# A change to a kernel

A Trainium2 kernel in raw Bass. Each change is traced through the code before it is run; then its result is given, and at the end why.

## The inputs

From the reference program:

~~~python
D_MODEL = 2048
BATCH = 1
SEQ = 256
DEPTH = 1
DEC_BATCH = 8
DEC_SEQ = 16
PAST_LEN = 128
CHUNK = 64
Q_BLOCK = 128
N_DIFF_HEADS = D_MODEL // 256
DIFF_QK_DIM = 64
DIFF_V_DIM = 2 * DIFF_QK_DIM
N_SB_HEADS = D_MODEL // 256
SB_HEAD_DIM = 128
DIFF_QK_COLS = N_DIFF_HEADS * 2 * DIFF_QK_DIM
DIFF_WIDTH = N_DIFF_HEADS * DIFF_V_DIM
SB_WIDTH = N_SB_HEADS * SB_HEAD_DIM
MIX_WIDTH = DIFF_WIDTH + SB_WIDTH
IN_SPLITS = (DIFF_QK_COLS, 2 * DIFF_QK_COLS, 2 * DIFF_QK_COLS + DIFF_WIDTH,
             2 * DIFF_QK_COLS + DIFF_WIDTH + SB_WIDTH,
             2 * DIFF_QK_COLS + DIFF_WIDTH + 2 * SB_WIDTH)
IN_COLS = 2 * DIFF_QK_COLS + DIFF_WIDTH + 3 * SB_WIDTH
PEER_HEADS = 8
PEER_N_KEYS = 128
PEER_EXPERTS = PEER_N_KEYS * PEER_N_KEYS
PEER_QUERY_DIM = 256
PEER_SUBKEY_DIM = PEER_QUERY_DIM // 2
PEER_TOPK = 16
PEER_TOKEN_BLOCK = 128
DEEPNORM_ALPHA = (2.0 * DEPTH) ** 0.25
DEEPNORM_BETA = (8.0 * DEPTH) ** -0.25
LN_EPS = 1e-5
SUBLN_EPS = 1e-5
~~~

The reference program's inputs, by name, type and shape:

~~~text
x_prompt: float32 [1, 256, 2048]
x_sample: float32 [8, 16, 2048]
cache_diff_k: float32 [1, 8, 128, 8, 2, 64]
cache_diff_v: float32 [1, 8, 128, 8, 128]
cache_sb_k: float32 [1, 8, 128, 8, 128]
cache_sb_v: float32 [1, 8, 128, 8, 128]
w_in: float32 [1, 2048, 6144]
w_out: float32 [1, 2048, 2048]
lam_q1: float32 [1, 64]
lam_k1: float32 [1, 64]
lam_q2: float32 [1, 64]
lam_k2: float32 [1, 64]
subln_g: float32 [1, 128]
ln1_g: float32 [1, 2048]
ln1_b: float32 [1, 2048]
ln2_g: float32 [1, 2048]
ln2_b: float32 [1, 2048]
peer_w_q: float32 [1, 2048, 2048]
peer_subkeys: float32 [1, 8, 2, 128, 128]
peer_u: float32 [1, 16384, 2048]
peer_v: float32 [1, 16384, 2048]
~~~

## The kernel

This version passes the check below. Parts that the changes do not touch are left out, as marked.

~~~python
import math
from contextlib import ExitStack
from functools import partial
import concourse.bass as bass
from concourse import mybir
F32 = mybir.dt.float32
F32R = mybir.dt.float32r
I32 = mybir.dt.int32
U32 = mybir.dt.uint32
ALU = mybir.AluOpType
ACT = mybir.ActivationFunctionType
AX_X = mybir.AxisListType.X
P = 128
D = 2048
DT = D // P
NB = 3
T = NB * P
H = 8
STREAMS, FRAMES = 8, 16
# ... lines 20 to 25 left out
KEYS = 128
K = 16
# ... lines 28 to 30 left out
ROW = 2048
UNIT = ROW // 2
UNITS = 12
HIGH_UNITS = 4
# ... lines 35 to 57 stand in the diff
            return ctx.enter_context(nc.sbuf_tensor(name, shape, dt))
        def sem(name):
            return ctx.enter_context(nc.semaphore(name))
        with ExitStack() as rounded:
            arena_r, x1_r, ln_rows_r = (
                rounded.enter_context(nc.sbuf_tensor(name, shape, F32R))
                for name, shape in (("arena_rounded", [P, 12 * ROW]), ("x_high", [P, DT, T]),
                                    ("w_high", [P, HIGH_UNITS, UNIT])))
        arena = sb("arena", [P, 12, ROW])
        x1 = sb("x1", [P, NB, D])
        ln_rows = sb("ln_rows", [P, 2, D])
        flat = arena[:, :, :].rearrange("p s c -> p (s c)")
        xT = flat[:, 0:DT * T].rearrange("p (t n) -> p t n", t=DT)
        squares = flat[:, 0:H * T]
        x1T = [flat[:, 0:ROW].rearrange("p (t n) -> p t n", t=DT),
# ... lines 73 to 81 left out
        w_low = arena_r[:, 6 * ROW:12 * ROW].rearrange("p (u n) -> p u n", u=UNITS)
        w_v_low = arena_r[:, 10 * ROW:12 * ROW].rearrange("p (t n) -> p t n", t=DT)
        cache = sb("cache", [P, 4, STREAMS * P])
        kd_past, ks_past, vd_past, vs_past = (cache[:, i, :].rearrange("p (b n) -> p b n", b=STREAMS)
# ... lines 86 to 92 stand in the diff
            taken[0] += n
            assert taken[0] <= 9728
# ... lines 95 to 110 left out
        rest = cut(2 * LANES * KEYS).rearrange("p (c l k) -> p c l k", c=2, l=LANES)
        sums = cut(2 * LANES * K * K).rearrange("p (c l i j) -> p c l i j", c=2, l=LANES, i=K)
        spare = [cut(ROW), cut(ROW)]
# ... lines 114 to 126 stand in the diff
        mean_mat = sb("mean_mat", [P, P])
        masks = sb("masks", [P, HOT_SLOTS * 256])
# ... lines 129 to 151 left out
        half_top = sb("half_top", [P, 2, LANES, K])
# ... lines 153 to 166 left out
        expert = sb("expert", [P, HEADS, K], U32)
        gate = sb("gate", [P, HEADS, K])
        idx_u = sb("idx_u", [P, 2, K], U32)
        idx_v = sb("idx_v", [P, 2, K], U32)
        dots = sb("dots", [P, 2, K])
        gelu = sb("gelu", [P, 2, K])
        coef = gate
        bank = [ctx.enter_context(nc.psum_tensor(f"bank{i}", [P, 512], F32)) for i in range(8)]
# ... lines 175 to 179 left out
        consts_loaded, rows_loaded, ln_loaded, subkeys_loaded = map(
            sem, ("consts_loaded", "rows_loaded", "ln_loaded", "subkeys_loaded"))
# ... lines 182 to 185 left out
        w_loaded = [sem(f"w_loaded{i}") for i in range(5)]
# ... lines 187 to 191 left out
        scores_read, logits_ready = sem("scores_read"), sem("logits_ready")
        min_ready, probs_ready, inv_ready = sem("min_ready"), sem("probs_ready"), sem("inv_ready")
        half_weights, weights_ready = sem("half_weights"), sem("weights_ready")
        neg_abs_ready, soft_ready, softplus_ready = sem("neg_abs_ready"), sem("soft_ready"), sem("softplus_ready")
        suffix_ready, exponent_ready, sticks_ready = sem("suffix_ready"), sem("exponent_ready"), sem("sticks_ready")
        transposed, wT_copied, values_done, oT_copied = (
            sem("transposed"), sem("wT_copied"), sem("values_done"), sem("oT_copied"))
        squared, meaned, rms_ready, rms_inv, diff_normed = (
            sem("squared"), sem("meaned"), sem("rms_ready"), sem("rms_inv"), sem("diff_normed"))
        def sems(name):
            return [sem(f"{name}_block0"), sem(f"{name}_blocks12")]
# ... lines 203 to 210 stand in the diff
        wo_used, out_projected, residual_ready, stats_ready = map(
            sems, ("wo_used", "out_projected", "residual_ready", "stats_ready"))
        ln1_step, ln1_sd, ln1_scaled, ln1_done = map(sems, ("ln1_step", "ln1_sd", "ln1_scaled", "ln1_done"))
        x1_transposed, x1T_copied = sems("x1_transposed"), sems("x1T_copied")
        query_done = sems("query_done")
        query_copied, key_scored, key_copied = (
            [[sem(f"{name}_group{g}_head{i}") for i in range(2)] for g in range(2)]
            for name in ("query_copied", "key_scored", "key_copied"))
        half_read, topk_step, over_ready, expo_ready, gates_ready = map(
# ... lines 220 to 226 stand in the diff
        ln2_step, ln2_weighted, ln2_sd, ln2_scaled, y_ready, y_stored = (
            sem("ln2_step"), sem("ln2_weighted"), sem("ln2_sd"), sem("ln2_scaled"), sem("y_ready"), sem("y_stored"))
        block = ctx.enter_context(nc.Block())
        LEAD = 1
# ... lines 231 to 234 left out
        def out_banks(n):
            return [bank[2 * (n % 2)], bank[2 * (n % 2) + 1]]
# ... lines 237 to 241 left out
        def _(sp):
# ... lines 243 to 302 left out
            for i in range(16):
                if i < RING:
                    sp.wait_ge(query_done[0], 3 * 4 + i + 1)
                else:
                    sp.wait_ge(wo_used[1], i - RING + 1)
                sp.dma_start(wq_slot[i % RING], w_out[i]).then_inc(ring_loaded[i % RING], 16)
            for i in range(16):
                if i < RING:
                    sp.wait_ge(wo_used[1], 16 - RING + i + 1)
                else:
# ... lines 313 to 346 stand in the diff
        def _(pool):
            n = [0]
# ... lines 349 to 390 left out
            def store_head(h):
# ... lines 392 to 395 left out
                pool.dma_start(v_out[h], v_new).then_inc(stored[2], 16)
            with pool.Fori(0, H) as h:
# ... lines 398 to 458 stand in the diff
                act.sem_inc(s, LEAD)
            def round_x(i):
                tiles = slice(i * DT // X_PARTS, (i + 1) * DT // X_PARTS)
# ... lines 462 to 471 left out
            def copy_qk(h, s):
# ... lines 473 to 475 left out
                src = bank[5 + s % 3][:, 0:T]
# ... lines 477 to 568 left out
            def copy_x1T(grp):
                for i in range(len(GROUPS[grp])):
                    for j in range(4):
                        act.wait_ge(x1_transposed[grp], i * 4 + j + 1)
                        act.activation(x1T[grp][:, 4 * j:4 * j + 4, i * P:(i + 1) * P],
                                       bank[4 + j][:, :].rearrange("p (t n) -> p t n", t=4),
                                       ACT.Copy).then_inc(x1T_copied[grp], 1)
            def copy_query(grp, j, i):
                n = len(GROUPS[grp]) * P
                act.wait_ge(query_done[grp], j * 4 + 2 * i + 2)
                act.activation(queryT[:, i, 0:2 * n], bank[4 + i][:, 0:2 * n], ACT.Copy)\
                   .then_inc(query_copied[grp][i], 1)
# ... lines 581 to 588 stand in the diff
                n = 2 * len(GROUPS[grp])
                act.wait_ge(over_ready[grp], j + 1)
                act.activation(expo[:, 0:n, :], over_max[:, 0:n, :], ACT.Exp).then_inc(expo_ready[grp], 1)
# ... lines 592 to 594 left out
            def copies(j):
# ... lines 596 to 599 left out
            copies(0)
            copies(1)
            gate_numerators(0, 0)
            copies(2)
# ... lines 604 to 614 stand in the diff
                   .then_inc(picks_copied, 1)
            def spread(b, i):
                act.wait_ge(hot_used, b * P + 4 * i + 4)
                src = bank[1 + i % 2][:, :].rearrange("p (n k) -> p n k", n=4)
# ... lines 619 to 674 stand in the diff
            pe.sem_inc(w_high_used, HIGH_UNITS)
            def project_qk(h, s, between={}):
# ... lines 677 to 681 left out
                for t in range(DT):
                    u, at = 2 * s + t // 8, (t % 8) * P
# ... lines 684 to 691 left out
                    mm = pe.matmul(out, high, x_low[:, t, :], start=False, stop=False)
# ... lines 693 to 813 left out
            def project_query(grp, j, i, c, slot):
# ... lines 815 to 817 left out
                for t in range(DT):
                    mm = pe.matmul(bank[4 + i][:, c * n:(c + 1) * n], slot[:, t * P:(t + 1) * P], x1T[grp][:, t, :],
                                   start=(t == 0), stop=(t == DT - 1))
                mm.then_inc(query_done[grp], 1)
            def score_keys(grp, j, i):
                nb = len(GROUPS[grp])
                pe.wait_ge(query_copied[grp][i], j + 1 + LEAD)
                pe.wait_ge(key_copied[grp][i], j + LEAD)
                for c in range(2):
                    for b in range(nb):
                        at = c * nb + b
                        mm = pe.matmul(bank[6 + i][:, at * KEYS:(at + 1) * KEYS], queryT[:, i, at * P:(at + 1) * P],
                                       subkT[:, j * 4 + 2 * i + c, :], start=True, stop=True)
                mm.then_inc(key_scored[grp][i], 1)
            def project_block0(i, between={}):
                chunk, g = OUT_ORDER[i]
                pe.wait_ge(wo_loaded[i % 4], (i // 4) * 16 + 16)
                project_out(0, g, w_slot[i % 4], [bank[5 + chunk % 3]], between)
            def mean_of_squares(j):
                pe.wait_ge(squared, j + 1)
                if j == 5:
                    pe.wait_ge(rms_ready, 1)
                pe.matmul(bank[j % 5][:, :], mean_mat[:, :], squares[:, j * 512:(j + 1) * 512], start=True,
# ... lines 841 to 886 left out
            for j in range(4):
                for i in range(2):
                    for c in range(2):
                        m = j * 4 + 2 * i + c
                        pe.wait_ge(ring_loaded[m % RING], ((16 + m) // RING) * 16 + 16)
                        project_query(1, j, i, c, wq_slot[m % RING])
                for i in range(2):
# ... lines 894 to 904 stand in the diff
                mm.then_inc(picks_turned, 1)
            def place_token(b, n):
                at = b * P + n
                i = at // 4
                if n % 4 == 0 and i >= 2:
                    pe.wait_ge(a_copied, 2 * (i - 1))
                pe.wait_ge(hot_ready, 2 * at + 2)
# ... lines 912 to 931 stand in the diff
        def _(dve):
            for s in half_read:
                dve.sem_inc(s, LEAD)
            dve.sem_inc(u_dotted, U_SLOTS)
            dve.sem_inc(v_added, V_SLOTS)
# ... lines 937 to 1032 left out
            def add_residual(grp, n, banks, groups):
                nb = len(banks)
                for i, out in enumerate(banks):
                    b = GROUPS[grp][i]
                    if i + 1 < nb:
                        dve.wait_ge(out_projected[grp], n * (nb - 1) + i + 1)
                    else:
                        dve.wait_ge(wo_used[grp], groups)
                    dve.scalar_tensor_tensor(out=x1_chunk(b, n), in0=x1_chunk(b, n), scalar=ALPHA, in1=out[:, :],
                                             op0=ALU.mult, op1=ALU.add).then_inc(residual_ready[grp], 1)
                for i in range(nb):
                    b = GROUPS[grp][i]
                    dve.wait_ge(residual_ready[grp], n * nb + i + 1)
                    dve.bn_stats(stats[:, b, n, :], x1_chunk(b, n)).then_inc(stats_ready[grp], 1)
# ... lines 1047 to 1075 left out
            def choose(grp, j, rows=None):
                nb = len(GROUPS[grp])
# ... lines 1078 to 1080 left out
                def ahead(ins):
                    n[0] += 1
                    ins.then_inc(topk_step[grp], 1)
                def settle(fill=True):
                    if rows and fill:
                        rows()
                    wait_apart(dve, "dve", topk_step[grp], j * PER + n[0])
                for i in range(2):
# ... lines 1089 to 1102 stand in the diff
                settle(fill=False)
                for c, lane in halves:
                    ins = dve.max_index(half_idx[:, c, lane, 8:16], half_top[:, c, lane, 8:16], rest[:, c, lane, :])
                    if (c, lane) != halves[-1]:
                        ahead(ins)
                    else:
                        ins.then_inc(half_read[grp], 1)
# ... lines 1110 to 1179 left out
                ahead(dve.tensor_tensor(expo_out[:, 0:nl, :], expo[:, 0:nl, :],
                                        expo_inv[:, 0:nl].rearrange("p (l o) -> p l o", o=1)
                                        .to_broadcast([P, nl, K]), ALU.mult))
                settle()
# ... lines 1184 to 1214 stand in the diff
                    dve.wait_ge(picks_copied, b + 1)
                if at >= HOT_SLOTS:
                    dve.wait_ge(hot_used, at - HOT_SLOTS + 1)
                slot = at % HOT_SLOTS
                dve.tensor_scalar(hot[:, slot, 0, :], iota_row[:, :], by_pick[:, 1, n:n + 1], None, ALU.is_equal)\
# ... lines 1220 to 1243 stand in the diff
                        dve.wait_ge(dense_added, 4 * b + j + 1)
# ... lines 1245 to 1306 stand in the diff
    import concourse.bacc as bacc
    from concourse.bass_utils import run_bass_kernel_spmd
    a = np.asarray
    x = np.concatenate([a(x_sample).reshape(P, D), a(x_prompt).reshape(2 * P, D)])
    w = a(w_in)[0]
    cols = lambda k: w[:, k * 1024:(k + 1) * 1024].reshape(DT, P, H, P).transpose(2, 1, 0, 3)
# ... lines 1313 to 1320 left out
    ins = {
# ... lines 1322 to 1328 left out
        "subln": a(subln_g)[0].reshape(P, 1),
        "ln1": wide(ln1_g, ln1_b), "ln2": wide(ln2_g, ln2_b),
# ... lines 1331 to 1336 stand in the diff
    arrays, args = {}, []
    for name, z in ins.items():
        arrays[name] = np.ascontiguousarray(z)
        args.append(nc.dram_tensor(name, z.shape, F32, kind="ExternalInput").ap())
# ... lines 1341 to 1346 stand in the diff
    kd_new, ks_new = (a(r[n]).reshape(H, P, T).transpose(2, 0, 1) for n in ("kd_out", "ks_out"))
    v_all = a(r["v_out"]).reshape(H, P, NB, 2, P).transpose(2, 1, 3, 0, 4).reshape(T, 2, H, P)
    rows = (kd_new.reshape(T, H, 2, 64), v_all[:, 0], ks_new, v_all[:, 1])
# ... lines 1350 to 1353 left out
~~~

## The check

Each version is built for the chip and then run in the instruction-level simulator with its race detector on. The run must end, and the outputs must be finite and agree with the reference within bounds. A version can fail by a data race, a semaphore race, a deadlock, NaN or inf, wrong values, a read of memory that it has not written, or a refusal by the build. The simulator fills memory that was never written with NaN and refuses most reads of bytes that still belong to an earlier tile. The race detector takes semaphore waits and drains, with what follows from them, as order. Queue order serves between TensorE's matmuls and transposes, except in the row-tile case below; on another engine it does not order a compute instruction's write after an earlier compute instruction's read, whatever the distance. It also counts as data races, when nothing orders them, two engines on one PSUM bank and 32-partition quadrant, reads included; two matmuls from different row tiles of one tiling mode into one bank and quadrant; and two Pool instructions in which different Q7 cores both read or both write the same 16 partitions, the cores being counted from each operand's start partition. A wait on an engine's compute instruction covers its earlier compute instructions. Most reads of SBUF or PSUM bytes last written under another tensor's name are refused, padding included.

## Change 1, to the kernel above

~~~diff
--- before.py
+++ after.py
@@ -35,23 +35,39 @@
 X_PARTS = 4
 U_SLOTS = 4
 V_SLOTS = 2
+V_ROWS = V_SLOTS + U_SLOTS
 RING = 4
+WEIGHT_PIECES = 32
 DENSE = 2
 GROUPS_DENSE = DENSE * 8
 TILES = KEYS
 A_CHUNK = 4
-A_SLOTS = 4
+A_SLOTS = 2
 HOT_SLOTS = 6
 LOW_KEYS = 96
-ADD_BEHIND = K + 4
-V_BEHIND = ADD_BEHIND + V_SLOTS
 HEADS = NB * H
+PLACES = 2 * H
+TOGETHER = H + 2
+LAST_ADDS = 24
+V_ALONE = H * K - LAST_ADDS + V_SLOTS
+HOT_PER_TILE = 12
+HOT_AT = (64, 92)
+S_SLOTS = 3
+S_BANKS = 5
+def group_at(p):
+    return p if p < H else p + H
+def adds_after(i):
+    return (i - TOGETHER * K + 1) * (H * K - LAST_ADDS) // ((PLACES - TOGETHER) * K)
+def tokens_after(b, t):
+    n = (t - HOT_AT[b]) * HOT_PER_TILE
+    return range(max(n, 0), max(min(n + HOT_PER_TILE, P), 0))
 GROUPS = ((0,), (1, 2))
 OUT_ORDER = ((0, 0), (1, 0), (2, 0), (0, 1), (1, 1), (2, 1), (0, 2), (0, 3), (1, 2), (1, 3), (2, 2), (2, 3),
              (3, 0), (3, 1), (3, 2), (3, 3))
 LANES = 4
+LN2_ORDER = (2, 0, 1)
 def build(nc, x_t, x_rows, w_heads, kd_cache, ks_cache, vd_cache, vs_cache, w_out, lam_vecs, subln,
-          ln1, ln2, w_q, subkeys, peer_u, peer_v, y_out, kd_out, ks_out, v_out, a_kept):
+          ln1, ln2, w_q, subkeys, peer_u, peer_v, u_tiles, y_out, kd_out, ks_out, v_out, a_kept, s_kept):
     ctx = ExitStack()
     with ctx:
         def sb(name, shape, dt=F32):
@@ -86,7 +102,9 @@
                                               for i in range(4))
         subkT = cache[:, 0:2, :].rearrange("p a n -> p (a n)").rearrange("p (g k) -> p g k", g=2 * H)
         queryT = cache[:, 2, :].rearrange("p (a n) -> p a n", a=2)
-        key_scores = cache[:, 3, :].rearrange("p (c l k) -> p c l k", c=2, l=LANES)
+        key_scores = [[cache[:, 3, :].rearrange("p (c l k) -> p c l k", c=2, l=LANES)] * 4,
+                      [flat[:, 3 * ROW + j * 1024:3 * ROW + (j + 1) * 1024]
+                       .rearrange("p (c l k) -> p c l k", c=2, l=LANES) for j in range(4)]]
         scratch = sb("scratch", [P, 9728])
         taken = [0]
         def cut(n):
@@ -114,13 +132,24 @@
         residual2 = cut(D)
         picked_keys = cut(2 * GROUPS_DENSE * K).rearrange("p (c g k) -> p c g k", c=2, g=GROUPS_DENSE)
         u_row = w_slot[0:U_SLOTS]
-        v_row = spare
+        v_row = spare + u_row
+        def v_place(j):
+            if j < V_ALONE:
+                return j % V_SLOTS, j // V_SLOTS + 1
+            turn, at = divmod(j - V_ALONE, V_ROWS)
+            if at < U_SLOTS:
+                return V_SLOTS + at, PLACES * K // U_SLOTS + turn + 1
+            return at - U_SLOTS, V_ALONE // V_SLOTS + turn + 1
         wq_slot = w_slot[4:6] + spare
         by_expert = [flat[:, 0:6 * ROW].rearrange("p (i n) -> p i n", n=P),
                      flat[:, 10 * ROW:12 * ROW].rearrange("p (i n) -> p i n", n=P)]
-        by_pick = rest.rearrange("p c l k -> p (c l k)")[:, 0:3 * P].rearrange("p (s n) -> p s n", s=3)
-        a_slot = sums.rearrange("p c l i j -> p (c l i j)").rearrange("p (s t n) -> p s t n", s=A_SLOTS, t=A_CHUNK)
-        v_tile = [ln_rows[:, 0, :], ln_rows[:, 1, :], cache[:, 0:2, :].rearrange("p a n -> p (a n)"),
+        x1T_block1 = spare[0].rearrange("p (t n) -> p t n", t=DT)
+        s_stage = spare[1][:, 0:S_SLOTS * 512].rearrange("p (s n) -> p s n", s=S_SLOTS)
+        by_pick = spare[1][:, S_SLOTS * 512:S_SLOTS * 512 + 3 * P].rearrange("p (s n) -> p s n", s=3)
+        chunks = sums.rearrange("p c l i j -> p (c l i j)").rearrange("p (s t n) -> p s t n", s=2 * A_SLOTS, t=A_CHUNK)
+        a_slot, s_slot = chunks[:, 0:A_SLOTS], chunks[:, A_SLOTS:2 * A_SLOTS]
+        ln2_rows = arena[:, 0:2, :]
+        tile = [ln_rows[:, 0, :], ln_rows[:, 1, :], cache[:, 0:2, :].rearrange("p a n -> p (a n)"),
                   cache[:, 2:4, :].rearrange("p a n -> p (a n)")]
         ident = sb("ident", [P, P])
         iota_row = sb("iota_row", [P, P])
@@ -203,8 +232,10 @@
         wo_loaded = [sem(f"wo_loaded{i}") for i in range(4)]
         wq_loaded = [sem(f"wq_loaded{i}") for i in range(4)]
         ring_loaded = [sem(f"ring_loaded{i}") for i in range(RING)]
-        tile_loaded = [sem(f"tile_loaded{i}") for i in range(RING)]
         a_loaded = [sem(f"a_loaded{i}") for i in range(A_SLOTS)]
+        s_spilled = [sem(f"s_spilled{i}") for i in range(S_SLOTS)]
+        s_loaded = [sem(f"s_loaded{i}") for i in range(A_SLOTS)]
+        x1T_kept, s_ready, s_gated = map(sem, ("x1T_kept", "s_ready", "s_gated"))
         picks_turned, picks_copied, hot_ready, hot_used, a_copied, a_spilled, tile_used = map(
             sem, ("picks_turned", "picks_copied", "hot_ready", "hot_used", "a_copied", "a_spilled", "tile_used"))
         residual2_ready, dense_added = sem("residual2_ready"), sem("dense_added")
@@ -220,7 +251,7 @@
             sems, ("half_read", "topk_step", "over_ready", "expo_ready", "gates_ready"))
         idx_copied = sem("idx_copied")
         u_loaded = [sem(f"u_loaded{i}") for i in range(U_SLOTS)]
-        v_loaded = [sem(f"v_loaded{i}") for i in range(V_SLOTS)]
+        v_loaded = [sem(f"v_loaded{i}") for i in range(V_SLOTS)] + u_loaded
         u_dotted, gelu_ready, coef_ready, v_added = (
             sem("u_dotted"), sem("gelu_ready"), sem("coef_ready"), sem("v_added"))
         ln2_stats = sem("ln2_stats")
@@ -313,34 +344,38 @@
                     sp.wait_ge(query_done[1], i - RING + 1)
                 sp.dma_start(wq_slot[i % RING], w_q[i]).then_inc(ring_loaded[i % RING], 16)
             def load_tile(t):
-                sp.dma_start(v_tile[t % RING], peer_v[t * P:(t + 1) * P, :]).then_inc(tile_loaded[t % RING], 16)
+                src = u_tiles[t] if t < TILES else peer_v[(t - TILES) * P:(t - TILES + 1) * P, :]
+                sp.dma_start(tile[t % RING], src).then_inc(ring_loaded[t % RING], 16)
             def load_a(c):
                 sp.dma_start(a_slot[:, c % A_SLOTS, :, :], a_kept[:, c * A_CHUNK:(c + 1) * A_CHUNK, :])\
                   .then_inc(a_loaded[c % A_SLOTS], 16)
             sp.wait_ge(ln1_done[1], 4 * 2)
             load_tile(0)
             load_tile(1)
-            sp.wait_ge(half_read[1], 4 + LEAD)
+            for i in range(2):
+                sp.wait_ge(key_scored[1][i], 4)
             load_tile(2)
+            sp.wait_ge(half_read[0], 4 + LEAD)
             load_tile(3)
-            sp.wait_ge(a_copied, 2 * P // 4)
-            sp.dma_start(a_kept[:, 0:LOW_KEYS, :], by_expert[0]).then_inc(a_spilled, 16)
-            sp.dma_start(a_kept[:, LOW_KEYS:TILES, :], by_expert[1]).then_inc(a_spilled, 16)
-            sp.wait_ge(gates_ready[1], 4)
-            sp.wait_ge(a_spilled, 32)
-            for c in range(2):
-                load_a(c)
             for t in range(RING, TILES):
                 sp.wait_ge(tile_used, t - RING + 1)
                 load_tile(t)
-                if t % A_CHUNK == 0 and t // A_CHUNK + 1 < TILES // A_CHUNK:
-                    load_a(t // A_CHUNK + 1)
-            sp.wait_ge(tile_used, TILES - 2)
-            sp.dma_start(ln_rows[:, :, :], ln2).then_inc(ln_loaded, 16)
-            for b in range(NB):
+            sp.wait_ge(gates_ready[1], 4)
+            sp.wait_ge(a_spilled, 32)
+            for c in range(A_SLOTS):
+                load_a(c)
+            for t in range(TILES):
+                sp.wait_ge(tile_used, TILES + t - RING + 1)
+                load_tile(TILES + t)
+                c = t // A_CHUNK
+                if t % A_CHUNK == A_CHUNK - 1 and 1 <= c < TILES // A_CHUNK - 1:
+                    load_a(c + 1)
+                if t == 40:
+                    sp.dma_start(ln2_rows, ln2).then_inc(ln_loaded, 16)
+            for n, b in enumerate(LN2_ORDER):
                 for half in range(2):
                     cols = slice(half * D // 2, (half + 1) * D // 2)
-                    sp.wait_ge(y_ready, 4 * b + 2 * half + 2)
+                    sp.wait_ge(y_ready, 4 * n + 2 * half + 2)
                     sp.dma_start(y_out[b][:, cols], last_rows[b][:, cols]).then_inc(y_stored, 16)
             sp.wait_ge(y_stored, 32 * NB)
         @block.gpsimd
@@ -398,61 +433,71 @@
                 store_head(h)
             def gates_of(g):
                 pool.wait_ge(gates_ready[0 if g < H else 1], g % H // 2 + 1)
-            def take_u(g):
+            def take_u(p):
+                g = group_at(p)
                 gates_of(g)
-                if g >= 2:
-                    pool.wait_ge(u_dotted, (g - 1) * K + U_SLOTS)
-                pool.tensor_copy(idx_u[:, g % 2, :], expert[:, g, :]).then_inc(idx_copied, 1)
-            def take_v(g):
-                gates_of(g)
-                if g >= GROUPS_DENSE + 2:
-                    pool.wait_ge(v_added, (g - 1 - GROUPS_DENSE) * K + V_SLOTS)
-                pool.tensor_copy(idx_v[:, g % 2, :], expert[:, g, :]).then_inc(idx_copied, 1)
+                if p >= 2:
+                    pool.wait_ge(u_dotted, (p - 1) * K + U_SLOTS)
+                pool.tensor_copy(idx_u[:, p % 2, :], expert[:, g, :]).then_inc(idx_copied, 1)
+            def take_v(q):
+                gates_of(GROUPS_DENSE + q)
+                if q >= 2:
+                    pool.wait_ge(v_added, (q - 1) * K + V_SLOTS)
+                pool.tensor_copy(idx_v[:, q % 2, :], expert[:, GROUPS_DENSE + q, :]).then_inc(idx_copied, 1)
             def gather_u(i):
-                g, k = i // K, i % K
+                p, k = i // K, i % K
                 pool.wait_ge(u_dotted, i + 1)
                 pool.indirect_dma_start(
                     out=u_row[k % U_SLOTS], out_offset=None, in_=peer_u,
-                    in_offset=bass.IndirectOffsetOnAxis(ap=idx_u[:, g % 2, k:k + 1], axis=0),
+                    in_offset=bass.IndirectOffsetOnAxis(ap=idx_u[:, p % 2, k:k + 1], axis=0),
                 ).then_inc(u_loaded[k % U_SLOTS], 16)
-            def gather_v(i):
-                g, k = GROUPS_DENSE + i // K, i % K
-                pool.wait_ge(v_added, i + 1)
+            def gather_v(j):
+                q, k = j // K, j % K
+                slot = v_place(j)[0]
+                if j < V_ALONE:
+                    pool.wait_ge(v_added, j + 1)
+                elif j < V_ALONE + U_SLOTS:
+                    pool.wait_ge(u_dotted, PLACES * K + j - V_ALONE + 1)
+                else:
+                    pool.wait_ge(v_added, j + 1 - U_SLOTS)
                 pool.indirect_dma_start(
-                    out=v_row[i % V_SLOTS], out_offset=None, in_=peer_v,
-                    in_offset=bass.IndirectOffsetOnAxis(ap=idx_v[:, g % 2, k:k + 1], axis=0),
-                ).then_inc(v_loaded[i % V_SLOTS], 16)
-            copies = 1
+                    out=v_row[slot], out_offset=None, in_=peer_v,
+                    in_offset=bass.IndirectOffsetOnAxis(ap=idx_v[:, q % 2, k:k + 1], axis=0),
+                ).then_inc(v_loaded[slot], 16)
+            copies = [1]
+            def next_u(i):
+                p, k = i // K, i % K
+                if k == 0:
+                    pool.wait_ge(idx_copied, copies[0])
+                gather_u(i)
+                if k == K // 2 and p + 1 < PLACES:
+                    take_u(p + 1)
+                    copies[0] += 1
+            def next_v(j):
+                if j % K == 0:
+                    take_v(j // K)
+                    copies[0] += 1
+                    pool.wait_ge(idx_copied, copies[0])
+                gather_v(j)
             pool.wait_ge(wo_used[0], 4 * 4)
             take_u(0)
-            for i in range(HEADS * K):
-                g, k = i // K, i % K
-                if k == 0:
-                    pool.wait_ge(idx_copied, copies)
-                gather_u(i)
-                if k == K // 2 and g + 1 < HEADS:
-                    take_u(g + 1)
-                    copies += 1
-                if i == GROUPS_DENSE * K:
-                    take_v(GROUPS_DENSE)
-                    copies += 1
-                    pool.wait_ge(query_done[1], 16)
-                    pool.wait_ge(idx_copied, copies)
-                    for j in range(V_SLOTS):
-                        gather_v(j)
-                j = i - GROUPS_DENSE * K - V_BEHIND
-                if j >= V_SLOTS:
-                    if j % K == 0:
-                        take_v(GROUPS_DENSE + j // K)
-                        copies += 1
-                        pool.wait_ge(idx_copied, copies)
-                    gather_v(j)
-            for j in range((HEADS - GROUPS_DENSE) * K - V_BEHIND, (HEADS - GROUPS_DENSE) * K):
-                if j % K == 0:
-                    take_v(GROUPS_DENSE + j // K)
-                    copies += 1
-                    pool.wait_ge(idx_copied, copies)
-                gather_v(j)
+            for i in range(TOGETHER * K + U_SLOTS):
+                next_u(i)
+            pool.wait_ge(tile_used, TILES)
+            for s in range(S_SLOTS):
+                pool.wait_ge(s_spilled[s], len(range(s, TILES // A_CHUNK, S_SLOTS)) * 16)
+            pool.wait_ge(hot_ready, 2 * DENSE * P)
+            for j in range(V_SLOTS):
+                next_v(j)
+            added = 0
+            for i in range(TOGETHER * K, PLACES * K):
+                if i + U_SLOTS < PLACES * K:
+                    next_u(i + U_SLOTS)
+                for j in range(added, adds_after(i)):
+                    next_v(j + V_SLOTS)
+                added = adds_after(i)
+            for j in range(added + V_SLOTS, H * K):
+                next_v(j)
         @block.scalar
         def _(act):
             for s in (oT_copied, sticks_ready, *query_copied[0], *query_copied[1], *key_copied[0], *key_copied[1]):
@@ -581,8 +626,9 @@
             def copy_keys(grp, j, i):
                 nb = len(GROUPS[grp])
                 act.wait_ge(key_scored[grp][i], j + 1)
-                act.wait_ge(half_read[grp], j + LEAD)
-                act.activation(key_scores[:, :, i * nb:(i + 1) * nb, :],
+                if grp == 0:
+                    act.wait_ge(half_read[grp], j + LEAD)
+                act.activation(key_scores[grp][j][:, :, i * nb:(i + 1) * nb, :],
                                bank[6 + i][:, 0:2 * nb * KEYS].rearrange("p (c b k) -> p c b k", c=2, b=nb),
                                ACT.Copy).then_inc(key_copied[grp][i], 1)
             def gate_numerators(grp, j):
@@ -604,11 +650,26 @@
             for i in range(2):
                 copy_query(0, 3, i)
             gate_numerators(0, 1)
-            def activate(g):
-                act.wait_ge(u_dotted, g * K + K + U_SLOTS)
-                if g >= 2:
-                    act.wait_ge(coef_ready, g - 1)
-                act.activation(gelu[:, g % 2, :], dots[:, g % 2, :], ACT.Gelu).then_inc(gelu_ready, 1)
+            def activate(p):
+                act.wait_ge(u_dotted, p * K + K + U_SLOTS)
+                if p >= 2:
+                    act.wait_ge(coef_ready, p - 1)
+                act.activation(gelu[:, p % 2, :], dots[:, p % 2, :], ACT.Gelu).then_inc(gelu_ready, 1)
+            def activate_dense(c):
+                act.wait_ge(tile_used, A_CHUNK * (c + 1))
+                if c >= S_SLOTS:
+                    act.wait_ge(s_spilled[c % S_SLOTS], c // S_SLOTS * 16)
+                act.activation(s_stage[:, c % S_SLOTS, :], bank[3 + c % S_BANKS][:, :], ACT.Gelu).then_inc(s_ready, 1)
+                act.wait_ge(s_ready, c + 1)
+                act.dma_start(s_kept[:, c * A_CHUNK:(c + 1) * A_CHUNK, :],
+                              s_stage[:, c % S_SLOTS, :].rearrange("p (t n) -> p t n", t=A_CHUNK))\
+                   .then_inc(s_spilled[c % S_SLOTS], 16)
+            def load_dense(c):
+                act.wait_ge(s_spilled[c % S_SLOTS], (c // S_SLOTS + 1) * 16)
+                if c >= A_SLOTS:
+                    act.wait_ge(s_gated, c - A_SLOTS + 1)
+                act.dma_start(s_slot[:, c % A_SLOTS, :, :], s_kept[:, c * A_CHUNK:(c + 1) * A_CHUNK, :])\
+                   .then_inc(s_loaded[c % A_SLOTS], 16)
             def copy_picks(b):
                 act.wait_ge(picks_turned, b + 1)
                 act.activation(by_pick, bank[0][:, 0:3 * P].rearrange("p (s n) -> p s n", s=3), ACT.Copy)\
@@ -619,56 +680,73 @@
                 for piece, (lo, hi) in zip(by_expert, ((0, LOW_KEYS), (LOW_KEYS, TILES))):
                     act.activation(piece[:, :, 4 * i:4 * i + 4].rearrange("p k n -> p n k"), src[:, :, lo:hi],
                                    ACT.Copy).then_inc(a_copied, 1)
-            def ln2_scale(b):
-                act.wait_ge(ln2_step, b * 3 + 1)
+            def ln2_scale(n, b):
+                act.wait_ge(ln2_step, n * 3 + 1)
                 act.activation(stdev[:, b:b + 1], moments[:, b, 1:2], ACT.Sqrt, bias=eps[:, :]).then_inc(ln2_sd, 1)
-                act.wait_ge(ln2_step, b * 3 + 3)
+                act.wait_ge(ln2_step, n * 3 + 3)
                 for j in range(4):
                     chunk = last_rows[b][:, j * 512:(j + 1) * 512]
                     act.activation(chunk, chunk, ACT.Identity, scale=rstd[:, b:b + 1], bias=shift[:, b:b + 1])\
                        .then_inc(ln2_scaled, 1)
             activate(0)
+            activate(1)
             for i in range(2):
                 copy_keys(0, 3, i)
-            for g in range(2):
-                gate_numerators(0, g + 2)
-                activate(g + 1)
-            activate(3)
+            gate_numerators(0, 2)
+            activate(2)
             ln1_deviation(1)
             ln1_scale(1)
             copy_x1T(1)
-            activate(4)
             act.wait_ge(ln1_done[1], 4 * 2)
             act.activation(residual2, x1[:, 2, :], ACT.Copy, scale=ALPHA).then_inc(residual2_ready, 1)
+            activate(3)
             def queries(j):
                 for i in range(2):
                     copy_query(1, j, i)
+                if j == 3:
+                    act.wait_ge(x1T_copied[1], 8)
+                    act.activation(x1T_block1, x1T[1][:, :, 0:P], ACT.Copy).then_inc(x1T_kept, 1)
                 for i in range(2):
                     copy_keys(1, j, i)
             queries(0)
-            activate(5)
-            for j in range(3):
-                queries(j + 1)
+            queries(1)
+            gate_numerators(0, 3)
+            activate(4)
+            queries(2)
+            queries(3)
+            dense = 0
+            for j, upto in enumerate((2, 6, 10, HOT_AT[0] // A_CHUNK)):
                 gate_numerators(1, j)
-                activate(6 + j)
-            gate_numerators(1, 3)
-            activate(9)
-            activate(10)
+                activate(5 + j)
+                for c in range(dense, upto):
+                    activate_dense(c)
+                dense = upto
             act.wait_ge(gates_ready[1], 4)
-            copy_picks(0)
-            for g in range(11, 15):
-                for i in range(8):
-                    spread(0, (g - 11) * 8 + i)
-                activate(g)
-            activate(15)
-            copy_picks(1)
-            act.wait_ge(a_spilled, 32)
-            for i in range(P // 4):
-                spread(1, i)
-            for g in range(16, HEADS):
-                activate(g)
-            for b in range(NB):
-                ln2_scale(b)
+            for t in range(HOT_AT[0], TILES):
+                for b in range(DENSE):
+                    if t == HOT_AT[b]:
+                        copy_picks(b)
+                        if b:
+                            activate(TOGETHER - 1)
+                            act.wait_ge(a_spilled, 32)
+                if t % A_CHUNK == A_CHUNK - 1:
+                    activate_dense(t // A_CHUNK)
+                for b in range(DENSE):
+                    for n in tokens_after(b, t):
+                        if n % 4 == 3:
+                            spread(b, n // 4)
+                        if b == 0 and n == P - 1:
+                            act.wait_ge(a_copied, 2 * P // 4)
+                            act.dma_start(a_kept[:, 0:LOW_KEYS, :], by_expert[0]).then_inc(a_spilled, 16)
+                            act.dma_start(a_kept[:, LOW_KEYS:TILES, :], by_expert[1]).then_inc(a_spilled, 16)
+            for c in range(TILES // A_CHUNK):
+                load_dense(c)
+                if c == K + A_SLOTS - 1:
+                    activate(TOGETHER)
+            for p in range(TOGETHER + 1, PLACES):
+                activate(p)
+            for n, b in enumerate(LN2_ORDER):
+                ln2_scale(n, b)
         @block.tensor
         def _(pe):
             pe.sem_inc(transposed, LEAD)
@@ -894,11 +972,12 @@
                     score_keys(1, j, i)
             def turn_picks(b):
                 groups = slice(b * H, (b + 1) * H)
-                pe.wait_ge(coef_ready, (b + 1) * H)
-                if b:
+                if b == 0:
+                    pe.wait_ge(coef_ready, H)
+                    pe.wait_ge(residual_ready[1], 8)
+                else:
+                    pe.wait_ge(gates_ready[1], 4)
                     pe.wait_ge(picks_copied, b)
-                else:
-                    pe.wait_ge(residual_ready[1], 8)
                 for s, picks in enumerate((picked_keys[:, 0, groups, :], picked_keys[:, 1, groups, :],
                                            coef[:, groups, :])):
                     mm = pe.transpose(bank[0][:, s * P:(s + 1) * P], picks.rearrange("p g k -> p (g k)"), ident[:, :])
@@ -912,20 +991,38 @@
                 slot = at % HOT_SLOTS
                 pe.matmul(bank[1 + n // 4 % 2][:, n % 4 * P:(n % 4 + 1) * P], hot[:, slot, 0, :], hot[:, slot, 1, :],
                           start=True, stop=True).then_inc(hot_used, 1)
-            for b in range(DENSE):
-                turn_picks(b)
-                for n in range(P):
-                    place_token(b, n)
+            pe.wait_ge(x1T_kept, 1)
+            for i in range(2):
+                pe.wait_ge(key_copied[1][i], 4 + LEAD)
+            for t in range(TILES):
+                for b in range(DENSE):
+                    if t == HOT_AT[b]:
+                        turn_picks(b)
+                c = t // A_CHUNK
+                pe.wait_ge(ring_loaded[t % RING], (WEIGHT_PIECES + t) // RING * 16 + 16)
+                if t % A_CHUNK == 0 and c >= S_BANKS:
+                    pe.wait_ge(s_ready, c - S_BANKS + 1)
+                for d in range(DT):
+                    mm = pe.matmul(bank[3 + c % S_BANKS][:, t % A_CHUNK * P:(t % A_CHUNK + 1) * P],
+                                   tile[t % RING][:, d * P:(d + 1) * P], x1T_block1[:, d, :], start=(d == 0),
+                                   stop=(d == DT - 1))
+                mm.then_inc(tile_used, 1)
+                for b in range(DENSE):
+                    for n in tokens_after(b, t):
+                        place_token(b, n)
+            pe.wait_ge(s_ready, TILES // A_CHUNK)
             pe.wait_ge(a_copied, 2 * DENSE * P // 4)
             for t in range(TILES):
-                pe.wait_ge(tile_loaded[t % RING], (t // RING) * 16 + 16)
+                at = TILES + t
+                pe.wait_ge(ring_loaded[at % RING], (WEIGHT_PIECES + at) // RING * 16 + 16)
                 c = t // A_CHUNK
                 if t % A_CHUNK == 0:
                     pe.wait_ge(a_loaded[c % A_SLOTS], (c // A_SLOTS) * 16 + 16)
+                    pe.wait_ge(s_gated, c + 1)
                 own = by_expert[0][:, t, :] if t < LOW_KEYS else by_expert[1][:, t - LOW_KEYS, :]
                 for b, coefs in enumerate((a_slot[:, c % A_SLOTS, t % A_CHUNK, :], own)):
                     for j in range(4):
-                        mm = pe.matmul(bank[4 * b + j][:, :], coefs, v_tile[t % RING][:, j * 512:(j + 1) * 512],
+                        mm = pe.matmul(bank[4 * b + j][:, :], coefs, tile[at % RING][:, j * 512:(j + 1) * 512],
                                        start=(t == 0), stop=(t == TILES - 1), skip_group_check=True)
                 mm.then_inc(tile_used, 1)
         @block.vector
@@ -1089,14 +1186,14 @@
                     wait_apart(dve, "dve", key_copied[grp][i], j + 1 + LEAD)
                 halves = [(c, lane) for c in range(2) for lane in range(nl)]
                 for c, lane in halves:
-                    ahead(dve.max(half_top[:, c, lane, 0:8], key_scores[:, c, lane, :]))
+                    ahead(dve.max(half_top[:, c, lane, 0:8], key_scores[grp][j][:, c, lane, :]))
                 settle(fill=False)
                 for c, lane in halves:
-                    ahead(dve.match_replace(rest[:, c, lane, :], half_top[:, c, lane, 0:8], key_scores[:, c, lane, :],
+                    ahead(dve.match_replace(rest[:, c, lane, :], half_top[:, c, lane, 0:8], key_scores[grp][j][:, c, lane, :],
                                             LOW))
                 for c, lane in halves:
                     ahead(dve.max_index(half_idx[:, c, lane, 0:8], half_top[:, c, lane, 0:8],
-                                        key_scores[:, c, lane, :]))
+                                        key_scores[grp][j][:, c, lane, :]))
                 settle(fill=False)
                 for c, lane in halves:
                     ahead(dve.max(half_top[:, c, lane, 8:16], rest[:, c, lane, :]))
@@ -1184,31 +1281,38 @@
                 assert n[0] == PER, n[0]
                 dve.tensor_copy(place(gate), split(expo_out[:, 0:nl, :])).then_inc(gates_ready[grp], 1)
             choose(0, 0)
-            def dot(b, g, k):
-                i = g * K + k
-                if k == 0 and g >= 2:
-                    dve.wait_ge(gelu_ready, g - 1)
+            def dot(i):
+                p, k = i // K, i % K
+                if k == 0 and p >= 2:
+                    dve.wait_ge(gelu_ready, p - 1)
                 slot = k % U_SLOTS
                 dve.wait_ge(u_loaded[slot], (i // U_SLOTS) * 16 + 16)
-                dve.tensor_tensor_reduce(u_row[slot], u_row[slot], x1[:, b, :], 1.0, 0.0, ALU.mult, ALU.add,
-                                         dots[:, g % 2, k:k + 1]).then_inc(u_dotted, 1)
-                if k == 3 and g > 0:
-                    weigh(g - 1)
-            def weigh(g):
+                dve.tensor_tensor_reduce(u_row[slot], u_row[slot], x1[:, 0 if p < H else 2, :], 1.0, 0.0, ALU.mult,
+                                         ALU.add, dots[:, p % 2, k:k + 1]).then_inc(u_dotted, 1)
+                if k == 3 and p > 0:
+                    weigh(p - 1)
+            def weigh(p):
+                g = group_at(p)
                 dve.wait_ge(gates_ready[0 if g < H else 1], g % H // 2 + 1)
-                dve.wait_ge(gelu_ready, g + 1)
-                dve.tensor_tensor(coef[:, g, :], gelu[:, g % 2, :], gate[:, g, :], ALU.mult).then_inc(coef_ready, 1)
-            def dots_of(g, k0=0, k1=K):
+                dve.wait_ge(gelu_ready, p + 1)
+                dve.tensor_tensor(coef[:, g, :], gelu[:, p % 2, :], gate[:, g, :], ALU.mult).then_inc(coef_ready, 1)
+            def dots_of(p, k0=0, k1=K):
                 for k in range(k0, k1):
-                    dot(g // H, g, k)
-            def dots_and_choice(g, grp, j):
+                    dot(p * K + k)
+            def dots_and_choice(p, grp, j):
                 at = [0]
                 def rows(every=False):
                     if at[0] < K:
                         upto = K if every else min(at[0] + 2, K)
-                        dots_of(g, at[0], upto)
+                        dots_of(p, at[0], upto)
                         at[0] = upto
                 choose(grp, j, rows)
+            def gate_dense(c):
+                dve.wait_ge(s_loaded[c % A_SLOTS], (c // A_SLOTS) * 16 + 16)
+                lo = c * A_CHUNK
+                gates = by_expert[0][:, lo:lo + A_CHUNK, :] if lo < LOW_KEYS else \
+                    by_expert[1][:, lo - LOW_KEYS:lo - LOW_KEYS + A_CHUNK, :]
+                dve.tensor_tensor(gates, gates, s_slot[:, c % A_SLOTS, :, :], ALU.mult).then_inc(s_gated, 1)
             def hot_token(b, n):
                 at = b * P + n
                 if n == 0:
@@ -1220,24 +1324,25 @@
                    .then_inc(hot_ready, 1)
                 dve.tensor_scalar(hot[:, slot, 1, :], iota_row[:, :], by_pick[:, 0, n:n + 1], by_pick[:, 2, n:n + 1],
                                   ALU.is_equal, ALU.mult).then_inc(hot_ready, 1)
-            def add_row(i):
-                g, k = GROUPS_DENSE + i // K, i % K
-                if i == 0:
+            def add_row(j):
+                q, k = j // K, j % K
+                if j == 0:
                     dve.wait_ge(residual2_ready, 1)
                 else:
-                    dve.wait_ge(v_added, i + V_SLOTS)
+                    dve.wait_ge(v_added, j + V_SLOTS)
                 if k == 0:
-                    dve.wait_ge(coef_ready, g + 1)
-                dve.wait_ge(v_loaded[i % V_SLOTS], (i // V_SLOTS) * 16 + 16)
-                dve.scalar_tensor_tensor(out=residual2, in0=v_row[i % V_SLOTS], scalar=coef[:, g, k:k + 1],
+                    dve.wait_ge(coef_ready, H + q + 1)
+                slot, fills = v_place(j)
+                dve.wait_ge(v_loaded[slot], fills * 16)
+                dve.scalar_tensor_tensor(out=residual2, in0=v_row[slot], scalar=coef[:, GROUPS_DENSE + q, k:k + 1],
                                          in1=residual2, op0=ALU.mult, op1=ALU.add).then_inc(v_added, 1)
             def add_dense(b):
-                dve.wait_ge(tile_used, TILES)
+                dve.wait_ge(tile_used, 2 * TILES)
                 for j in range(4):
                     dve.scalar_tensor_tensor(out=x1_chunk(b, j), in0=x1_chunk(b, j), scalar=ALPHA,
                                              in1=bank[4 * b + j][:, :], op0=ALU.mult, op1=ALU.add)\
                        .then_inc(dense_added, 1)
-            def ln2(b):
+            def ln2(n, b):
                 rows = last_rows[b]
                 for j in range(4):
                     if b < DENSE:
@@ -1245,62 +1350,63 @@
                     elif j == 0:
                         dve.wait_ge(v_added, H * K + V_SLOTS)
                     dve.bn_stats(stats[:, b, j, :], rows[:, j * 512:(j + 1) * 512]).then_inc(ln2_stats, 1)
-                dve.wait_ge(ln2_stats, 4 * (b + 1))
+                dve.wait_ge(ln2_stats, 4 * (n + 1))
                 dve.bn_aggr(moments[:, b, :], stats[:, b, :, :].rearrange("p n s -> p (n s)")).then_inc(ln2_step, 1)
-                dve.wait_ge(ln2_sd, b + 1)
+                dve.wait_ge(ln2_sd, n + 1)
                 dve.reciprocal(rstd[:, b:b + 1], stdev[:, b:b + 1]).then_inc(ln2_step, 1)
-                dve.wait_ge(ln2_step, b * 3 + 2)
+                dve.wait_ge(ln2_step, n * 3 + 2)
                 dve.scalar_tensor_tensor(out=shift[:, b:b + 1], in0=moments[:, b, 0:1], scalar=-1.0,
                                          in1=rstd[:, b:b + 1], op0=ALU.mult, op1=ALU.mult).then_inc(ln2_step, 1)
                 dve.wait_ge(ln_loaded, 32)
                 for q in range(4):
                     cols = slice(q * 512, (q + 1) * 512)
-                    dve.wait_ge(ln2_scaled, 4 * b + q + 1)
-                    dve.tensor_tensor(rows[:, cols], rows[:, cols], ln_rows[:, 0, cols], ALU.mult)\
+                    dve.wait_ge(ln2_scaled, 4 * n + q + 1)
+                    dve.tensor_tensor(rows[:, cols], rows[:, cols], ln2_rows[:, 0, cols], ALU.mult)\
                        .then_inc(ln2_weighted, 1)
-                    dve.wait_ge(ln2_weighted, 4 * b + q + 1)
-                    dve.tensor_tensor(rows[:, cols], rows[:, cols], ln_rows[:, 1, cols], ALU.add)\
+                    dve.wait_ge(ln2_weighted, 4 * n + q + 1)
+                    dve.tensor_tensor(rows[:, cols], rows[:, cols], ln2_rows[:, 1, cols], ALU.add)\
                        .then_inc(y_ready, 1)
-            for g in range(3):
-                dots_and_choice(g, 0, g + 1)
-                add_residual(1, g, out_banks(g), g * 4 + 4)
-            dots_of(3)
+            dots_and_choice(0, 0, 1)
+            dots_of(1, 0, 8)
+            add_residual(1, 0, out_banks(0), 4)
+            dots_of(1, 8, 16)
+            add_residual(1, 1, out_banks(1), 2 * 4)
+            dots_and_choice(2, 0, 2)
+            add_residual(1, 2, out_banks(2), 3 * 4)
             add_residual(1, 3, out_banks(3), 4 * 4)
             ln1_moments(1)
-            dots_of(4, 0, 4)
+            dots_of(3, 0, 2)
             ln1_shift(1)
-            dots_of(4, 4, 8)
+            dots_of(3, 2, 6)
             ln1_affine(1, 0)
-            dots_of(4, 8, 12)
+            dots_of(3, 6, 10)
             ln1_affine(1, 1)
-            dots_of(4, 12, 16)
-            dots_of(5)
+            dots_of(3, 10, 16)
+            dots_and_choice(4, 0, 3)
             for j in range(4):
-                dots_and_choice(6 + j, 1, j)
-            dots_of(10)
-            for g in range(11, 15):
-                for k in range(K):
-                    dot(g // H, g, k)
-                    for n in range(2):
-                        hot_token(0, ((g - 11) * K + k) * 2 + n)
-            dots_of(15)
-            done = 0
-            for i in range(H * K):
-                g, k = GROUPS_DENSE + i // K, i % K
-                dot(g // H, g, k)
-                if i > 4:
-                    for n in range(done, min(done + 12, P)):
-                        hot_token(1, n)
-                    done = min(done + 12, P)
-                if i >= ADD_BEHIND:
-                    add_row(i - ADD_BEHIND)
-            weigh(HEADS - 1)
-            for i in range(H * K - ADD_BEHIND, H * K):
-                add_row(i)
-            for b in range(DENSE):
-                add_dense(b)
-            for b in range(NB):
-                ln2(b)
+                dots_and_choice(5 + j, 1, j)
+            for n in range(P):
+                hot_token(0, n)
+            dots_of(TOGETHER - 1)
+            for n in range(P):
+                hot_token(1, n)
+            added = 0
+            for i in range(TOGETHER * K, PLACES * K):
+                dot(i)
+                if i - TOGETHER * K < TILES // A_CHUNK:
+                    if i == TOGETHER * K:
+                        dve.wait_ge(a_copied, 2 * DENSE * P // 4)
+                    gate_dense(i - TOGETHER * K)
+                for j in range(added, adds_after(i)):
+                    add_row(j)
+                added = adds_after(i)
+            weigh(PLACES - 1)
+            for j in range(added, H * K):
+                add_row(j)
+            for n, b in enumerate(LN2_ORDER):
+                if b < DENSE:
+                    add_dense(b)
+                ln2(n, b)
 def kernel(x_prompt, x_sample, cache_diff_k, cache_diff_v, cache_sb_k, cache_sb_v, w_in, w_out, lam_q1, lam_k1,
            lam_q2, lam_k2, subln_g, ln1_g, ln1_b, ln2_g, ln2_b, peer_w_q, peer_subkeys, peer_u, peer_v):
     import numpy as np
@@ -1331,6 +1437,7 @@
         "w_q": wq,
         "subkeys": a(peer_subkeys)[0].reshape(2 * H, KEYS, P).transpose(2, 0, 1),
         "peer_u": a(peer_u)[0], "peer_v": a(peer_v)[0],
+        "u_tiles": a(peer_u)[0].reshape(TILES, P, DT, P).transpose(0, 3, 2, 1).reshape(TILES, P, ROW),
     }
     outs = {"y_out": (NB, P, D), "kd_out": (H, P, T), "ks_out": (H, P, T), "v_out": (H, P, NB, 256)}
     nc = bacc.Bacc("TRN2", target_bir_lowering=False, num_devices=1)
@@ -1341,6 +1448,7 @@
     for name, shape in outs.items():
         args.append(nc.dram_tensor(name, shape, F32, kind="ExternalOutput").ap())
     args.append(nc.dram_tensor("a_kept", (P, KEYS, P), F32, kind="Internal").ap())
+    args.append(nc.dram_tensor("s_kept", (P, KEYS, P), F32, kind="Internal").ap())
     build(nc, *args)
     r = run_bass_kernel_spmd(nc, [arrays], core_ids=[0]).results[0]
     y = a(r["y_out"]).reshape(T, D)
~~~

### Trace

1. Hunks in order.
- Constants: A_SLOTS 4 to 2; V_ROWS, WEIGHT_PIECES=32, PLACES=16, TOGETHER=10, V_ALONE=106, HOT_AT, S_SLOTS=3, S_BANKS=5, LN2_ORDER; new DRAM u_tiles and s_kept.
- Views: group 1's key_scores move into arena; v_row gains u_row; x1T_block1 takes spare[0]; s_stage and by_pick share spare[1]; sums splits into a_slot and s_slot; ln2_rows moves to arena 0:2; v_tile becomes tile.
- Semaphores: tile_loaded goes, tile loads now increment ring_loaded; s_spilled, s_loaded, x1T_kept, s_ready, s_gated are new; v_loaded appends u_loaded.
- SP: 256 tile loads, a_slot reloads, ln2 load at t=40. Pool: sparse u for blocks 0 and 2, later v gathers.
- ACT: activate_dense, load_dense, x1T_block1 copy, a_kept spill.
- PE: a first dense pass over u_tiles in banks 3 to 7, hot tokens interleaved.
- DVE: gate_dense, reordered dots and adds, ln2 in LN2_ORDER. Host: u_tiles, s_kept.

2. Pieces of ring_loaded: w_out gives 16, w_q 16, so each of the four semaphores gets 8 loads, 128. PE waits for tile t at `(WEIGHT_PIECES + t) // RING * 16 + 16`: t=0 gives 144, t=4 gives 160, and the last, 255, gives 71*16+16=1152 = 16*(8+64). The totals agree.

3. Are the loads on one ring_loaded separated by their consumers? Within w_q, piece i ≥ 4 waits `sp.wait_ge(query_done[1], i - RING + 1)`, so piece 12 is issued after PE has consumed piece 8. Tiles from t=4 wait `tile_used, t - RING + 1`. The handover is the remaining place. After piece 15 (query_done[1] ≥ 12), SP meets `sp.wait_ge(ln1_done[1], 4 * 2)`, then `load_tile(0)` and `load_tile(1)`.

4. Does ln1_done[1] ≥ 8 imply that query piece 12 was consumed? No: ln1_done[1] comes from ln1_affine(1, 0) and (1, 1), before group 1's queries, which read x1T[1]. ACT also waits for ln1_done[1] ≥ 8 before `queries(0)`. So it adds nothing after query_done[1] ≥ 12. That value covers m=0..11 only.
Thus piece 12's DMA on ring_loaded[0] and tile 0's DMA on the same semaphore can both be in flight. PE's wait for m=12 is `((16 + m) // RING) * 16 + 16` = 7*16+16 = 128. The count is 112 when both start; sixteen increments out of the thirty-two meet the wait. Piece 13 and tile 1 do the same on ring_loaded[1].

5. Does the common SP queue order them? The Trainium skill's DMA page says a DMA's increments come from engines that finish independently, and that two DMAs in flight on one semaphore can let a wait pass before the earlier one has landed. Order on each single engine does not fix the sum: engine 0 may have counted for tile 0 while engine 15 has not counted for piece 12. The old code had tile_loaded for tiles, so this mixing is new. Memory is not the conflict: tile[0] is ln_rows, piece 12 goes to w_slot[4]. The fault is the wait at 128 being met by different increments.

6. Tiles 2 and 3: `sp.wait_ge(key_scored[1][i], 4)` for both i comes after every project_query on PE, so pieces 14 and 15 were waited for. key_scored also frees subkT and queryT; half_read[0] ≥ 5 frees key_scores[0]. These two handovers are ordered.

7. x1T_block1 over spare[0]: copy_query(1, 3, 1) waits for query_done[1] ≥ 16, so wq pieces in spare are finished; x1T_copied[1] ≥ 8 covers its source. PE waits for x1T_kept. Banks 4 to 7 are cleared by ACT's earlier copies and `key_copied[1][i], 4 + LEAD`; bank 3 by residuals that precede x1T.

8. First dense pass: c=0 uses bank 3, c=5 returns there after s_ready ≥ 1, c=31 uses bank 4 after s_ready ≥ 27. Lhs is [inner d, expert], rhs [inner d, token]; the host transpose (0, 3, 2, 1) gives that. s_stage slot 0 is rewritten at c=3 after s_spilled[0] ≥ 16. Hence no second DMA is outstanding on that semaphore.

9. Hot tokens: block 0 begins at t=64, twelve a tile, ending at t=74; block 1 at 92 ends at 102. coef_ready ≥ 8 needs weigh(7), done inside p=8's dots, before hot_token(0, 0). by_pick is rewritten at picks_turned 2, after PE's place_token(0, 127), which waited for hot_ready 256. ACT's a_spilled wait precedes spread(1). No cycle shows: activate(9) needs dots of p=9, placed after hot_token(0, 127).

10. gate_dense: c=0 at i=160, 17 at 177, 31 at 191. load_dense(17) waits for s_gated 16, from i=175; activate(10) then waits for u_dotted 180, dot(175). weigh(10) at i=179 follows. s_slot over sums is safe since ACT waited for gates_ready[1] ≥ 4. PE's second pass waits for s_gated c+1 and s_ready 32.

11. v slots: Pool waits for tile_used 128, all s_spilled and hot_ready 512 before refilling spare. j=106 goes to slot 2, fill 65 after 64 u loads, gated by u_dotted 257, which is dot(252). j=110 reuses slot 0, fill 54, after add 104. Adds reach 104 at i=255; row 96 is added at i=249 after weigh(14) at 243. The u to v handover on u_loaded is separated, unlike the w_q to tile one.

12. ln2_rows covers by_expert[0] keys 0 to 31; at t=40 tile_used ≥ 165 means keys through 36 are consumed. ln_loaded 32 is its second load. This one is ordered.

13. Weighing: the remaining chains close in the printed lines. Step 4 stands on every schedule as a missing order: SP can issue tiles 0 and 1 while PE's waits at 128 are still unmet. Wrong query data would be only a timing consequence. The forecast is a semaphore race on ring_loaded[0], or [1].

Verdict before the run: it fails with a semaphore race (chance of passing: 9 in 100).

### Result

The version failed with a semaphore race.

~~~text
SemaphoreRace: PE (I-5187) waits for semaphore $166 ring_loaded0 >= 128, which can be met by SP (I-299) (incremented it to 128) and also by SP (I-307) (incremented it to 144): on hardware the wait may pass after either.
~~~

## Trying a fix

Step 4 found this fault. The PE wait for `ring_loaded0 >= 128` is the one for query piece 12; SP I-299 is likely that piece, raising the count to 128, and I-307 tile 0, raising it to 144. Tiles 0 and 1 need PE's completion of pieces 12 and 13 first.

~~~diff
--- before.py
+++ after.py
@@ -351,6 +351,7 @@
                   .then_inc(a_loaded[c % A_SLOTS], 16)
             sp.wait_ge(ln1_done[1], 4 * 2)
-            load_tile(0)
-            load_tile(1)
+            for t in range(2):
+                sp.wait_ge(query_done[1], 16 - RING + t + 1)
+                load_tile(t)
             for i in range(2):
                 sp.wait_ge(key_scored[1][i], 4)
~~~

`query_done[1]` reaches 13 and 14 only after PE's waits for pieces 12 and 13, so the increments of tiles 0 and 1 follow those waits; `key_scored` already guards tiles 2 and 3. All 16 pieces are issued earlier and no query needs a tile, so no cycle is expected. No space or semaphore is added. The remaining risk is a second fault hidden behind this first report, in the large reordered schedule or the left-out lines. Chance of passing: 85 in 100.

The patched version passed the check.

The pass confirms the missing order: tiles 0 and 1 now follow PE's waits for pieces 12 and 13. It was not run on a chip. The two waits, at 13 and 14, cure the fault, but the tiles did not need PE's completion of pieces 12 and 13, as was said before the run. A wait on SP for piece 12 or 13 to land, `ring_loaded` at 128, would put the tile's increments after those that PE's wait counts (not run). As patched, tile 0 cannot load during the query on piece 12, nor tile 1 during those on pieces 12 and 13; separate tile semaphores would allow it. The wait for tile 1 was not tested alone.

## Why change 1 failed

For a wait for at least a count of DMA increments, an uncounted increment is safe only when it is ordered after the wait, or after the increments that the wait counted. The message applies that rule, and the Trainium skill's DMA page gives its ground: the engines of one DMA finish independently. A chip could be harmed, PE reading `wq_slot[0]` before the piece has landed (not run). Before the change, tile loads had `tile_loaded` to themselves.

The trace in hindsight. Steps 2 to 5 decided it, and the message and the patched version's pass bear them out for `ring_loaded[0]`; no message reported `ring_loaded[1]`, whose handover follows from the same lines. The bank 3 remark in step 7 and the second `ln_loaded` count in step 12 lean partly on left-out lines.

To carry over. When a new DMA stream is put on the semaphores of an older one, check that its increments on each semaphore are ordered after every wait for the older stream's loads there, or after the increments which that wait counts; counts that add up do not show this.
